# Row-blocked layout for the expert score buffer S, with the borrowed-buffer bookkeeping that follows, and a new loop and column order in the modulation matvec

A Trainium2 kernel in Tile, reviewed for correctness before it was run.

## The reference

~~~python
import jax, jax.numpy as jnp
from jax import lax
import numpy as np
D_MODEL = 2048
BATCH = 1
SEQ = 256
DEPTH = 1
D_MIX = D_MODEL
LRU_WIDTH = D_MIX // 2
CONF_WIDTH = D_MIX - LRU_WIDTH
LRU_HEADS = 8
LRU_HEAD_DIM = LRU_WIDTH // LRU_HEADS
LRU_CONV_WIDTH = 4
LRU_C = 8.0
CONF_GROUPS = 8
CONF_KERNEL = 31
IN_COLS = 2 * LRU_WIDTH + 2 * CONF_WIDTH
PEER_HEADS = 8
PEER_N_KEYS = 128
PEER_N_EXPERTS = PEER_N_KEYS * PEER_N_KEYS
PEER_TOPK = 16
PEER_QUERY_DIM = 256
PEER_HALF = PEER_QUERY_DIM // 2
PEER_BLOCK = 128
N_MOD = 6
EPS = 1e-6
kernel_name = "hymba_rglru_conformer_peer_block"
def rms_norm(x, g):
    xf = x.astype(jnp.float32)
    y = xf * lax.rsqrt(jnp.mean(xf * xf, axis=-1, keepdims=True) + EPS)
    return (y * g.astype(jnp.float32)).astype(x.dtype)
def layer_norm(x, g, b):
    xf = x.astype(jnp.float32)
    mu = jnp.mean(xf, axis=-1, keepdims=True)
    var = jnp.mean(jnp.square(xf - mu), axis=-1, keepdims=True)
    y = (xf - mu) * lax.rsqrt(var + EPS)
    return (y * g.astype(jnp.float32) + b.astype(jnp.float32)).astype(x.dtype)
def modulate(h, shift, scale):
    return h * (1.0 + scale[:, None, :]) + shift[:, None, :]
def causal_depthwise_conv(x, w, b):
    k = w.shape[0]
    y = lax.conv_general_dilated(
        x, w[:, None, :].astype(x.dtype), window_strides=(1,), padding=[(k - 1, 0)],
        dimension_numbers=('NWC', 'WIO', 'NWC'), feature_group_count=x.shape[-1])
    return y + b
def _linear_recurrence_combine(e1, e2):
    a1, b1 = e1
    a2, b2 = e2
    return a1 * a2, a2 * b1 + b2
def rg_lru(x, wa, ba, wx, bx, lam):
    bsz, seq, width = x.shape
    xh = x.reshape(bsz, seq, LRU_HEADS, LRU_HEAD_DIM)
    r = jax.nn.sigmoid(jnp.einsum('bshi,hij->bshj', xh, wa).reshape(bsz, seq, width) + ba)
    i = jax.nn.sigmoid(jnp.einsum('bshi,hij->bshj', xh, wx).reshape(bsz, seq, width) + bx)
    log_a = -LRU_C * jax.nn.softplus(-lam.astype(jnp.float32)) * r.astype(jnp.float32)
    a = jnp.exp(log_a)
    mult = jnp.sqrt(-jnp.expm1(2.0 * log_a))
    u = mult * (i * x).astype(jnp.float32)
    _, h = lax.associative_scan(_linear_recurrence_combine, (a, u), axis=1)
    return h.astype(x.dtype)
def hybrid_mixer(h, w_in, lru_conv_w, lru_conv_b, lru_wa, lru_ba, lru_wx, lru_bx, lru_lambda,
                 conf_dw_w, conf_dw_b, conf_ln_g, conf_ln_b, w_out):
    proj = h @ w_in
    lru_x, lru_g, conf_v, conf_g = jnp.split(
        proj, [LRU_WIDTH, 2 * LRU_WIDTH, 2 * LRU_WIDTH + CONF_WIDTH], axis=-1)
    xl = causal_depthwise_conv(lru_x, lru_conv_w, lru_conv_b)
    y_lru = rg_lru(xl, lru_wa, lru_ba, lru_wx, lru_bx, lru_lambda) * jax.nn.gelu(lru_g)
    z = conf_v * jax.nn.sigmoid(conf_g)
    z = causal_depthwise_conv(z, conf_dw_w, conf_dw_b)
    z = jax.nn.silu(layer_norm(z, conf_ln_g, conf_ln_b))
    return jnp.concatenate([y_lru, z], axis=-1) @ w_out
def peer_ffn(h, wq, subkeys, u_table, v_table):
    bsz, seq, d = h.shape
    t = bsz * seq
    hf = h.reshape(t, d)
    q = (hf @ wq).reshape(t, PEER_HEADS, 2, PEER_HALF)
    scores = jnp.einsum('thpd,hpnd->thpn', q.astype(jnp.float32), subkeys.astype(jnp.float32))
    s1, i1 = lax.top_k(scores[:, :, 0], PEER_TOPK)
    s2, i2 = lax.top_k(scores[:, :, 1], PEER_TOPK)
    cand = (s1[..., :, None] + s2[..., None, :]).reshape(t, PEER_HEADS, PEER_TOPK * PEER_TOPK)
    cs, ci = lax.top_k(cand, PEER_TOPK)
    row = jnp.take_along_axis(i1, ci // PEER_TOPK, axis=-1)
    col = jnp.take_along_axis(i2, ci % PEER_TOPK, axis=-1)
    expert_idx = row * PEER_N_KEYS + col
    gates = jax.nn.softmax(cs, axis=-1).astype(h.dtype)
    n_blk = t // PEER_BLOCK
    def expert_block(args):
        hb, ib, gb = args
        u = jnp.take(u_table, ib, axis=0)
        act = jnp.einsum('cd,chkd->chk', hb, u)
        w = gb * jax.nn.gelu(act)
        v = jnp.take(v_table, ib, axis=0)
        return jnp.einsum('chk,chkd->cd', w, v)
    out = lax.map(expert_block, (hf.reshape(n_blk, PEER_BLOCK, d),
                                 expert_idx.reshape(n_blk, PEER_BLOCK, PEER_HEADS, PEER_TOPK),
                                 gates.reshape(n_blk, PEER_BLOCK, PEER_HEADS, PEER_TOPK)))
    return out.reshape(bsz, seq, d)
def setup_inputs(seed: int = 0) -> dict:
    key = jax.random.key(seed)
    ks = jax.random.split(key, 26)
    f32 = jnp.float32
    nrm = lambda k, shape, s: jax.random.normal(k, shape, f32) * s
    gain = lambda k, n: 1.0 + 0.02 * jax.random.normal(k, (DEPTH, n), f32)
    u_a = jax.random.uniform(ks[14], (DEPTH, LRU_WIDTH), f32, 0.9, 0.999)
    s_l = u_a ** (1.0 / LRU_C)
    lru_lambda = jnp.log(s_l) - jnp.log1p(-s_l)
    return {
        "x": jax.random.normal(ks[0], (BATCH, SEQ, D_MODEL), f32),
        "c": jax.random.normal(ks[1], (BATCH, D_MODEL), f32),
        "w_mod": nrm(ks[2], (DEPTH, D_MODEL, N_MOD * D_MODEL), 0.2 * D_MODEL ** -0.5),
        "b_mod": nrm(ks[3], (DEPTH, N_MOD * D_MODEL), 0.02),
        "g_pre_mix": gain(ks[4], D_MODEL),
        "g_post_mix": gain(ks[5], D_MODEL),
        "g_pre_ffn": gain(ks[6], D_MODEL),
        "g_post_ffn": gain(ks[7], D_MODEL),
        "w_in": nrm(ks[8], (DEPTH, D_MODEL, IN_COLS), D_MODEL ** -0.5),
        "lru_conv_w": nrm(ks[9], (DEPTH, LRU_CONV_WIDTH, LRU_WIDTH), LRU_CONV_WIDTH ** -0.5),
        "lru_conv_b": nrm(ks[10], (DEPTH, LRU_WIDTH), 0.02),
        "lru_wa": nrm(ks[11], (DEPTH, LRU_HEADS, LRU_HEAD_DIM, LRU_HEAD_DIM), LRU_HEAD_DIM ** -0.5),
        "lru_ba": nrm(ks[12], (DEPTH, LRU_WIDTH), 0.02),
        "lru_wx": nrm(ks[13], (DEPTH, LRU_HEADS, LRU_HEAD_DIM, LRU_HEAD_DIM), LRU_HEAD_DIM ** -0.5),
        "lru_bx": nrm(ks[15], (DEPTH, LRU_WIDTH), 0.02),
        "lru_lambda": lru_lambda,
        "conf_dw_w": nrm(ks[16], (DEPTH, CONF_KERNEL, CONF_WIDTH), CONF_KERNEL ** -0.5),
        "conf_dw_b": nrm(ks[17], (DEPTH, CONF_WIDTH), 0.02),
        "conf_ln_g": gain(ks[18], CONF_WIDTH),
        "conf_ln_b": nrm(ks[19], (DEPTH, CONF_WIDTH), 0.02),
        "w_out": nrm(ks[20], (DEPTH, D_MIX, D_MODEL), D_MIX ** -0.5),
        "peer_wq": nrm(ks[21], (DEPTH, D_MODEL, PEER_HEADS * PEER_QUERY_DIM), D_MODEL ** -0.5),
        "peer_subkeys": nrm(ks[22], (DEPTH, PEER_HEADS, 2, PEER_N_KEYS, PEER_HALF), PEER_HALF ** -0.5),
        "peer_u": nrm(ks[23], (DEPTH, PEER_N_EXPERTS, D_MODEL), D_MODEL ** -0.5),
        "peer_v": nrm(ks[24], (DEPTH, PEER_N_EXPERTS, D_MODEL), PEER_HEADS ** -0.5),
    }
def reference(x, c, w_mod, b_mod, g_pre_mix, g_post_mix, g_pre_ffn, g_post_ffn, w_in,
              lru_conv_w, lru_conv_b, lru_wa, lru_ba, lru_wx, lru_bx, lru_lambda,
              conf_dw_w, conf_dw_b, conf_ln_g, conf_ln_b, w_out,
              peer_wq, peer_subkeys, peer_u, peer_v):
    c_act = jax.nn.silu(c)
    for l in range(DEPTH):
        mod = c_act @ w_mod[l] + b_mod[l]
        sh1, sc1, gt1, sh2, sc2, gt2 = jnp.split(mod, N_MOD, axis=-1)
        h = modulate(rms_norm(x, g_pre_mix[l]), sh1, sc1)
        y = hybrid_mixer(h, w_in[l], lru_conv_w[l], lru_conv_b[l], lru_wa[l], lru_ba[l],
                         lru_wx[l], lru_bx[l], lru_lambda[l], conf_dw_w[l], conf_dw_b[l],
                         conf_ln_g[l], conf_ln_b[l], w_out[l])
        x = x + gt1[:, None, :] * rms_norm(y, g_post_mix[l])
        h = modulate(rms_norm(x, g_pre_ffn[l]), sh2, sc2)
        y = peer_ffn(h, peer_wq[l], peer_subkeys[l], peer_u[l], peer_v[l])
        x = x + gt2[:, None, :] * rms_norm(y, g_post_ffn[l])
    return x
_drawn_inputs = setup_inputs
def setup_inputs(seed=0):
    import zlib
    import numpy as np
    out = dict(_drawn_inputs(seed))
    spreads = {}
    factors = {'g_pre_mix': 7.232,
     'g_post_mix': 6.913,
     'g_pre_ffn': 2.962,
     'g_post_ffn': 36.622,
     'lru_conv_b': 4.052,
     'lru_ba': 8.0,
     'lru_bx': 8.0,
     'conf_dw_b': 16.348,
     'conf_ln_g': 27.63,
     'conf_ln_b': 24.458}
    for name, (base, spread) in spreads.items():
        noise = np.random.default_rng([zlib.crc32(name.encode()), seed]).standard_normal(out[name].shape)
        drawn = base * np.exp(spread * noise) if base else spread * noise
        out[name] = __import__('jax').numpy.asarray(drawn.astype(out[name].dtype))
    for name, factor in factors.items():
        out[name] = (out[name] * factor).astype(out[name].dtype)
    return out
~~~

## The kernel before

This version passed the check below.

Parts that the change does not touch are left out, as marked.

~~~python
import itertools
import numpy as np
from contextlib import ExitStack
import concourse.bass as bass
import concourse.bacc as bacc
import concourse.tile as tile
from concourse import mybir
from concourse.bass_utils import run_bass_kernel_spmd
F32 = mybir.dt.float32
F32R = mybir.dt.float32r
I32 = mybir.dt.int32
U32 = mybir.dt.uint32
BF = mybir.dt.bfloat16
AF = mybir.ActivationFunctionType
OP = mybir.AluOpType
PSUM = bass.MemoryType.PSUM
DRAM = bass.MemoryType.DRAM
T = 256
D = 2048
KT = D // 128
W = 1024
CT = W // 128
CK = 31
LK = 4
NH = 8
NK = 128
TOPK = 16
NE = NK * NK
EPS = 1e-6
HP = 120
HPV = 40
NU = 16
DMAF = 1.0
LAG = 3
DOTS = 3
SLACK = 0
UG = 2
BURST = 1
AHEAD = 10
QPARTS = ((0, 6), (6, 12), (12, 16))
MANV = {mybir.EngineType.DVE}
RKB = 28
GTS = ((16,) * 8, (16,) * 7 + (8, 4, 4))
PAT = 0
KB = ((0, 1), (1, 3), (3, 6), (6, 9), (9, 12), (12, 14), (14, 16))
PRH = 1000
BST = (0,)
MIT = (1, 1, 0)
NPP = 1
NMISC = 2
GM = ("11010110", "11010110", "00111100", "10110010")
HPW = 0
VLAG = 3
KSPL = 6
CBE = "PA"
TLAG = 3
XUF = 4
ORDER = 1
WO = (1, 0)
MSTEP = (1, 0)
NFIRST = 10
NACC = 5
DU = 1536
KU = DU // 128
GU = D - DU
KSL = (6, 6, 4)
DV = 1536
GV = D - DV
UPARTS = ((0, 6), (6, 12))
PCOLS = {}
# ... lines 71 to 77 left out
NPC = _n
def build(nc, tc, A, stop=None):
    ctx = ExitStack()
    pool = lambda name, bufs=1, **kw: tc.tile_pool(name=name, bufs=bufs, **kw)
    keep = ctx.enter_context(pool("keep"))
    dram = ctx.enter_context(pool("dram", space=DRAM))
    def split(h, l, src, eng=None):
        nc.scalar.activation(h, src, AF.Copy)
        (eng or nc.vector).tensor_tensor(l, src, h, op=OP.subtract)
    ident = keep.tile([128, 128], F32, name="ident")
    iot = keep.tile([128, 128], F32, name="iot")
    identr = keep.tile([128, 128], F32R, name="identr")
    ipart = keep.tile([128, 1], F32, name="ipart")
    npart = keep.tile([128, 1], F32, name="npart")
    epsc = keep.tile([128, 1], F32, name="epsc")
    sel = keep.tile([128, 1], F32, name="sel")
    g2col = keep.tile([128, KT], F32, name="g2col")
    modc = keep.tile([128, 6, KT], F32, name="modc")
    bmc = keep.tile([128, 6 * KT], F32, name="bmc")
    gpf = keep.tile([128, KT], F32, name="gpf")
    cs32 = keep.tile([128, KT, 32], F32, name="cs32")
    ei = keep.tile([128, 2, NK], I32, name="ei")
    gt = keep.tile([128, 2, NK], F32, name="gt")
    tab = keep.tile([128, 1], F32, name="tab")
    actg = keep.tile([128, 2, NK], F32, name="actg")
    nc.gpsimd.iota(iot, pattern=[[1, 128]], base=0, channel_multiplier=0, allow_small_or_imprecise_dtypes=True)
    nc.gpsimd.iota(ipart, pattern=[[0, 1]], base=0, channel_multiplier=1, allow_small_or_imprecise_dtypes=True)
    nc.vector.tensor_scalar(ident, iot, ipart, None, op0=OP.is_equal)
    nc.vector.memset(epsc, EPS)
# ... lines 107 to 111 left out
    x1t = dram.tile([128, KT, T], F32, name="x1t")
    x1d = dram.tile([2, 128, D], F32, name="x1d")
    cold = dram.tile([2, 128, NK], BF, name="cold")
    g2d = dram.tile([KT, 128], F32, name="g2d")
    R = ctx.enter_context(pool("rf")).tile([128, RKB * 256], F32, name="R")
    slots = ctx.enter_context(pool("rh"))
    def slot(tag, kb, dt=F32):
        return slots.tile([128, kb * 256], dt, tag=tag, name=f"s{tag}")
    def view(v, shape, dt):
        if dt != F32 and dt != F32R:
            v = v.bitcast(dt)
        if len(shape) == 2:
# ... lines 124 to 150 left out
    p1 = ExitStack()
    p1p = p1.enter_context(pool("p1"))
    PF = Area(0, 76, p1p.tile([128, 76 * 256], F32, name="PF"))
    PR = Area(0, 52, p1p.tile([128, 52 * 256], F32R, name="PR"))
# ... lines 155 to 162 left out
    zc = yT[:, CT:, :]
    spare = [[v[:, a:a + 4, :].rearrange("p a b -> p (a b)").rearrange("p (k c) -> p k c", c=128) for a in at]
             for v, at in ((yT, (4,)), (yH, (8, 12)), (yL, (8, 12)))]
    zrow = PF.t(512, dt=BF)[:1]
    nc.gpsimd.memset(zrow, 0.0)
    ar = Area(0, RKB)
    prm = ar.t(NPC)
# ... lines 170 to 184 left out
    psA = ExitStack()
    pp = psA.enter_context(pool("pp", NPP, space=PSUM))
    pacc = psA.enter_context(pool("pacc", NACC, space=PSUM))
    pmisc = psA.enter_context(pool("pmisc", NMISC, space=PSUM))
    with tc.high_priority(offset=PRH):
        nc.sync.dma_start(prm, A["prm"])
    def col(name, i=None):
        a, b = PCOLS[name]
        return prm[:, a:b] if i is None else prm[:, a + i:a + i + 1]
    nc.vector.memset(onesD, 1.0 / D)
    nc.vector.memset(onesW, 1.0 / W)
    nc.scalar.activation(csil, col("c"), AF.Silu)
    nc.vector.tensor_copy(cs32, csil[:, :, None].to_broadcast([128, KT, 32]))
    nc.vector.tensor_copy(bmc, col("b_mod"))
    nc.vector.tensor_copy(gpf, col("g_post_ffn"))
    nc.vector.tensor_scalar(wdw, col("conf_dw_w"), 0.5, None, op0=OP.mult)
    nc.vector.tensor_scalar(hba[:, 0], col("lru_ba"), 0.5, None, op0=OP.mult)
    nc.vector.tensor_scalar(hba[:, 1], col("lru_bx"), 0.5, None, op0=OP.mult)
    wm = A["w_mod"]
    misc = lambda: pmisc.tile([128, 512], F32, name="misc")
    accum = lambda: pacc.tile([128, T], F32, name="acc")
    pick = lambda v: v.rearrange("p (j q) -> p j q", q=4)
    def modchunk(m, j):
        ps = pp.tile([128, 512], F32, name="modps")
        for a in range(4):
            t = wring()
            with tc.high_priority(offset=HP):
                nc.sync.dma_start(t, wm[a * 512:a * 512 + 512, m * D + j * 512:m * D + j * 512 + 512]
                                 .rearrange("(g p) n -> p g n", p=128))
            for g in range(4):
                nc.tensor.matmul(ps[32 * g:32 * g + 32, :], cs32[:, 4 * a + g, :], t[:, g, :], start=a == 0, stop=a == 3,
                                 tile_position=(0, 32 * g))
            if a < 3:
                yield
        s = modsR()
        nc.scalar.activation(s, ps, AF.Copy)
        tp = misc()
        for q in range(4):
            nc.tensor.matmul(tp[:, q:q + 1], s[:, 128 * q:128 * q + 128], sel, start=True, stop=True)
        nc.vector.tensor_tensor(modc[:, m, 4 * j:4 * j + 4], tp[:, :4], bmc[:, m * KT + 4 * j:m * KT + 4 * j + 4],
                                op=OP.add)
        yield
    def modfull(m, new, misc, ring, st, n, dma, k0=0, k1=KT):
        ps = new()
        for k in range(k0, k1):
            for a in range(0, D, n):
                t = ring()
                with tc.high_priority(offset=HP):
                    dma.dma_start(t, wm[k * 128:(k + 1) * 128, m * D + a:m * D + a + n])
                for b in range(0, n, 512):
                    g = (a + b) // 512
                    nc.tensor.matmul(ps[32 * g:32 * g + 32, :], cs32[:, k, :], t[:, b:b + 512], start=k == k0,
                                     stop=k == k1 - 1, tile_position=(0, 32 * g))
                if k < k1 - 1 or a + n < D:
                    yield
        s = st()
        nc.scalar.activation(s, ps, AF.Copy)
        tp = misc()
        for q in range(4):
            nc.tensor.transpose(tp[:, 128 * q:128 * q + 128], s[:, 128 * q:128 * q + 128], ident)
        nc.vector.tensor_tensor(pick(modc[:, m, :]), tp.rearrange("p (q j r) -> p j q r", q=4, r=32)[:, :, :, 0],
                                pick(bmc[:, m * KT:m * KT + KT] if k0 == 0 else modc[:, m, :]), op=OP.add)
        yield
    def inv_rms(ms):
        r = rsR()
        nc.scalar.activation(r, ms, AF.Sqrt, bias=epsc)
        nc.vector.reciprocal(r, r)
        return r
    def meansq(src, ones, n):
        ps = misc()
        for k in range(n):
            sq = sqR()
            nc.scalar.activation(sq, src(k), AF.Square)
            nc.tensor.matmul(ps[:, :T], ones, sq, start=k == 0, stop=k == n - 1)
        return ps[:, :T]
    for q in range(4):
        with tc.high_priority(offset=PRH):
            nc.sync.dma_start(xT[:, 4 * q:4 * q + 4, :], A["xT"][:, 4 * q:4 * q + 4, :])
    ms = meansq(lambda k: xT[:, k, :], onesD, KT)
    nc.scalar.activation(mx, ms, AF.Copy)
    rstd = inv_rms(ms)
    for q in range(4):
# ... lines 267 to 286 left out
    def hchunk(j):
        sl = slice(4 * j, 4 * j + 4)
        nc.vector.scalar_tensor_tensor(a1[:, sl], modc[:, 1, sl], 1.0, col("g_pre_mix")[:, sl], op0=OP.add, op1=OP.mult)
        for k in range(4 * j, 4 * j + 4):
            nc.vector.tensor_scalar(xn[:, k, :], xn[:, k, :], a1[:, k:k + 1], modc[:, 0, k:k + 1], op0=OP.mult, op1=OP.add)
            split(hH(k), hL(k), xn[:, k, :])
    KH = KT // 2
    def slab(ps, src, k0, k1, rh, rl, first, last):
        n = k1 - k0
        w, h, l = (x()[:, :n, :] for x in (fring, Hring, Lring))
        with tc.high_priority(offset=HP):
            nc.sync.dma_start(w, src[:, k0:k1, :])
            split(h, l, w)
        for k in range(k0, k1):
            nc.tensor.matmul(ps, h[:, k - k0, :], rh(k), start=first and k == k0, stop=False)
            nc.tensor.matmul(ps, h[:, k - k0, :], rl(k), start=False, stop=False)
        for k in range(k0, k1):
            nc.tensor.matmul(ps, l[:, k - k0, :], rh(k), start=False, stop=last and k == k1 - 1)
    mring = lambda: wring().rearrange("p a b -> p (a b)")
    mods = itertools.chain(*(modfull(m, lambda: pp.tile([128, 512], F32, name="modps"), misc, mring, modsR, D, nc.sync)
# ... lines 307 to 311 left out
    def begin(j, i):
        ct = (3, 2, 0, 1)[i % 4] * CT + i // 4
        if j == 0:
            if i % 2 == 0:
                begun[ct] = pacc.tile([128, 512], F32, name="acc")
                nc.tensor.matmul(begun[ct], zrow[:, :128], zrow, start=True, stop=False)
            else:
                begun[ct] = begun[ct - CT if i % 4 == 3 else ct + CT]
        slab(begun[ct][:, i % 2 * T:i % 2 * T + T], A["w_in"][ct], 4 * j, 4 * j + 4, hH, hL, False, j == 3 and i % 2 == 1)
# ... lines 321 to 434 left out
    GO = 4
    for g in range(0, KT, GO):
# ... lines 437 to 442 left out
        for i in range(GO):
            k = g + i
            to = [t() if k else v for t, v in zip((sqR, sqR, prR), sums)]
            nc.scalar.activation(to[0], pa[i], AF.Square)
            nc.scalar.activation(yT[:, k, :], pa[i], AF.Copy, scale=g1[:, k:k + 1])
            nc.scalar.activation(to[1], yT[:, k, :], AF.Square)
            nc.vector.tensor_tensor(to[2], yT[:, k, :], xT[:, k, :], op=OP.mult)
# ... lines 450 to 455 left out
    for i, ps in enumerate((pst[0][:, :T], pst[1][:, :T], pst[1][:, T:])):
        nc.tensor.matmul(ps, onesD, sums[i], start=True, stop=False)
        nc.tensor.matmul(ps, onesD, last[i], start=False, stop=True)
    mod2 = modfull(5, lambda: pp.tile([128, 512], F32, name="modps"), misc,
                   lambda: wring().rearrange("p a b -> p (a b)"), modsR, D, nc.sync, 0, KSPL)
# ... lines 461 to 465 left out
    def norm(a, b):
# ... lines 467 to 470 left out
        for k in range(a, b):
            nc.scalar.activation(yT[:, k, :], yT[:, k, :], AF.Identity, scale=a2[:, k:k + 1], bias=modc[:, 3, k:k + 1])
        nc.scalar.activation(hp[0][i][p], yT[s], AF.Copy)
    def low(a, b):
        s = (slice(None), slice(a, b))
# ... lines 476 to 507 left out
    if stop == 1:
        nc.sync.dma_start(A["dbg"][0], xT)
        nc.sync.dma_start(A["dbg"][1], yT)
        psA.close()
        p1.close()
        ctx.close()
        return
    psA.close()
    psB = ExitStack()
    HB = (GU + 511) // 512
    ph2 = psB.enter_context(pool("ph2", space=PSUM))
    pacc = psB.enter_context(pool("paccB", 5 - HB, space=PSUM))
    pmisc = psB.enter_context(pool("pmiscB", 1, space=PSUM))
    h2n = ph2.tile([128, 2, 512 * HB], F32, name="h2n")
    for tt in range(2):
        for q in range(KT - KU):
            nc.tensor.transpose(h2n[:, tt, 128 * q:128 * q + 128], yT[:, KU + q, tt * 128:tt * 128 + 128], ident)
    p1.close()
    S = ctx.enter_context(pool("sp")).tile([128, NK, T], F32, name="S")
    def rows(a, n):
        return S[:, a:a + n, :]
    def flat(a, n):
        return S[:, a:a + n, :].rearrange("p a b -> p (a b)")
    UW = UPARTS[0][1]
    ua = Area(0, RKB - 9)
    sb = Area(0, 12, slot("b", 12, F32R))
    uHr = sb.ring(2, UW, 128)
    uLr = sb.ring(2, UW, 128)
    gjR = ua.ring(1, GU, dt=BF)
    tk0 = ua.at / 256
    scR = ua.ring(2, 2, NK)
    vR, ixR, xfR = ua.ring(2, 2, TOPK), ua.ring(2, 2, TOPK, dt=U32), ua.ring(2, 2, TOPK)
    cdR, ceR = ua.ring(2, 60), ua.ring(2, 60)
    jkR = ua.ring(2, 60)
    csR, piR, pfR, efR, exR, nmR = (ua.ring(2, TOPK, dt=d) for d in (F32, U32, F32, F32, F32, F32))
    tk1 = ua.at / 256
    ufR = Area(RKB - 9, RKB).ring(3, UW * 128)
    guS = [ua.t(GU) for _ in range(int((ua.end - ua.at) // GU))]
    sub = kc(flat(0, 8))
    qring = Ring([rows(8, 2), rows(10, 2)])
    nc.sync.dma_start(sub, A["sub"])
    units = []
    dve = lambda n, ap=0, w=1.0: 69 + n * w / 0.96 + 61 * ap
    def topk(h, tt, s0):
        v, ix = vR(), ixR()
        for step in range(5):
            for a in range(2):
# ... lines 555 to 560 left out
                elif step == 3:
                    nc.vector.max(v[:, a, 8:16], s0[:, a, :])
                else:
                    nc.vector.max_index(ix[:, a, 8:16], v[:, a, 8:16], s0[:, a, :])
                yield dve(NK)
        xf = xfR()
        nc.scalar.activation(xf[:, 0, :], ix[:, 0, :], AF.Copy, scale=float(NK))
        nc.scalar.activation(xf[:, 1, :], ix[:, 1, :], AF.Copy)
        cd, ce = cdR(), ceR()
        for o, src in ((cd, v), (ce, xf)):
# ... lines 571 to 589 left out
        yield dve(60)
        nc.scalar.activation(pf, pi, AF.Copy)
        nm, ex = nmR(), exR()
        o = h * TOPK
        nc.scalar.activation(nm[:, 0:1], cs[:, 0:1], AF.Copy, scale=-1.0)
        nc.scalar.activation(ex, cs, AF.Exp, bias=nm[:, 0:1], accum_out=nm[:, 1:2])
        yield 0
        for k in range(TOPK):
            nc.vector.scalar_tensor_tensor(jkR(), iot[:, :60], pf[:, k:k + 1], ce, op0=OP.is_equal, op1=OP.mult,
                                           accum_out=ef[:, k:k + 1])
            if k % 2:
                yield 2 * dve(60, 1)
        nc.scalar.activation(ei[:, tt, o:o + TOPK], ef, AF.Copy)
        nc.vector.reciprocal(nm[:, 2:3], nm[:, 1:2])
        nc.scalar.activation(gt[:, tt, o:o + TOPK], ex, AF.Copy, scale=nm[:, 2:3])
        units.extend((tt, o + k) for k in range(TOPK))
        yield dve(8)
    tops, free, dots, gone, lent, late = [], list(guS), [], [], {}, []
    clock = [0, 0.0, 0.0]
    def gathers():
        while free and units and clock[2] > 0:
            clock[2] -= GU * 512 / 360
            g = free.pop(0)
            tt, s_ = units.pop(0)
            nc.gpsimd.indirect_dma_start(out=g, out_offset=None, in_=A["ug"],
                                         in_offset=bass.IndirectOffsetOnAxis(ap=ei[:, tt, s_:s_ + 1], axis=0))
            dots.append((g, tt, s_, clock[0]))
    def dot():
        g, tt, s_, _ = dots.pop(0)
        nc.vector.scalar_tensor_tensor(gjR(), g, 1.0, h2n[:, tt, :GU], op0=OP.mult, op1=OP.mult,
                                       accum_out=actg[:, tt, s_:s_ + 1])
        if not any(g is x for x in gone):
            free.append(g)
        return dve(GU)
    def retire(r):
        for at in [x for x in lent if r <= x < r + AHEAD]:
            g = lent.pop(at)
            gone.append(g)
            free[:] = [f for f in free if f is not g]
            late.append((at, g))
        for x in [x for x in late if x[0] <= r]:
            late.remove(x)
            while any(d[0] is x[1] for d in dots):
                dot()
    def lend(at):
        lent[at] = flat(at, UG)[:, :GU]
        free.append(lent[at])
    def fill(ns, load, pe):
        clock[0] += 1
        clock[1] += ns
        clock[2] = min(clock[2] + (pe - load) * DMAF, BURST * GU * 512 / 360)
        gathers()
        while clock[1] > 0:
            if tops and tops[0][0] + TLAG <= clock[0] and (clock[0] % DOTS or not (dots and dots[0][3] + LAG <= clock[0])):
                t = tops.pop(0)
                try:
                    clock[1] -= next(t[1])
                    tops.insert(min(1, len(tops)), t)
                except StopIteration:
                    gathers()
            elif dots and dots[0][3] + LAG <= clock[0]:
                clock[1] -= dot()
                gathers()
            else:
                clock[1] = 0.0
    def finish():
        for t in tops.pop(0)[1]:
            clock[1] -= t
        gathers()
    def piece(ps, src, k0, k1, end):
        n = (k1 - k0) * 128
        w = kc(ufR()[:, :n])
        uh, ul = uHr(), uLr()
        with tc.high_priority(offset=HP):
            nc.sync.dma_start(w, src[:, k0:k1, :])
            split(uh[:, :k1 - k0], ul[:, :k1 - k0], w)
        for k in range(k0, k1):
            nc.tensor.matmul(ps, uh[:, k - k0, :], hH(k), start=k == 0, stop=False)
            nc.tensor.matmul(ps, uh[:, k - k0, :], hL(k), start=False, stop=False)
        for k in range(k0, k1):
            nc.tensor.matmul(ps, ul[:, k - k0, :], hH(k), start=False, stop=k == end - 1)
    def room(k0, k1):
        n = (k1 - k0) * 128
        fill((k1 - k0) * 327 - dve(n) + SLACK, n * 512 / 360, (k1 - k0) * 327)
    urows = list(range(NK // 2, NK)) + list(range(NK // 2))
    state = {}
    def upiece():
        if "parts" not in state or not state["parts"]:
            state["r"] = r = urows.pop(0)
            state["parts"] = list(UPARTS)
            state["ps"] = accum()
            retire(r)
            if r == 60 - 3 * XUF - 4:
                ufR.aps = [v for v in ufR.aps if not any(v is w for w in more)] + last
        r, ps = state["r"], state["ps"]
        k0, k1 = state["parts"].pop(0)
        piece(ps, A["ud"][r], k0, k1, KU)
        if k1 == KU:
            nc.scalar.activation(S[:, r, :], ps, AF.Copy)
        room(k0, k1)
    for at in list(range(12, 60 - 3 * XUF - UG, UG)) + list(range(102, 129 - UG, UG)):
        lend(at)
    more = [flat(60 - 3 * i - 3, 3) for i in range(XUF)]
    with tc.manual_schedule(engines={mybir.EngineType.DVE}):
        for h in range(NH):
            if h != 1:
                n = 4 if h == 0 else 2
                cols = [accum() for _ in range(n)]
                for k0, k1 in QPARTS:
                    for a in range(n):
                        piece(cols[a], A["wq"][2 * h + a], k0, k1, KT)
                        room(k0, k1)
                qss = [qring() for _ in range(n // 2)]
                for a in range(n):
                    nc.scalar.activation(qss[a // 2][:, a % 2, :], cols[a], AF.Copy)
            qs = qss.pop(0)
            if h == 0:
# ... lines 707 to 709 left out
            for tt in range(2):
                ps = misc()
                for a in range(2):
                    nc.tensor.matmul(ps[:, 128 * a:128 * a + 128], qs[:, a, tt * 128:tt * 128 + 128],
                                     sub[:, 2 * h + a, :], start=True, stop=True)
                while len(tops) >= 2:
                    finish()
                sc = scR()
                nc.scalar.activation(sc, ps[:, :256].rearrange("p (a b) -> p a b", a=2), AF.Copy)
                tops.append((clock[0], topk(h, tt, sc)))
            for _ in range(NU):
                upiece()
        while tops:
            upiece()
    e2 = ei.rearrange("p a b -> p (a b)")
    ci, c16 = flat(60, 1).bitcast(I32), flat(61, 1).bitcast(BF)[:, :2 * NK]
    nc.vector.tensor_scalar(ci, e2, NK - 1, None, op0=OP.bitwise_and)
    nc.vector.tensor_copy(c16, ci)
    for tt in range(2):
        nc.sync.dma_start(cold[tt], c16[:, tt * 128:tt * 128 + 128])
    xa = Area(tk0, tk1)
    last = xa.ring(int(xa.end - xa.at) // (UW * 128), UW * 128).aps
    with tc.manual_schedule(engines={mybir.EngineType.DVE}):
        while urows or state["parts"]:
# ... lines 734 to 740 left out
    ra = Area(16, 18)
    ri, rf = ra.t(2 * NK, dt=I32), ra.t(2 * NK)
    nc.vector.tensor_scalar(ri, e2, 7, None, op0=OP.logical_shift_right)
    nc.vector.tensor_copy(rf, ri)
    for tt in range(2):
        ps = misc()
        for i, src in enumerate((rf[:, tt * 128:tt * 128 + 128], gt[:, tt, :], actg[:, tt, :])):
            nc.tensor.transpose(ps[:, 128 * i:128 * i + 128], src, ident)
        nc.scalar.activation(trs[tt], ps[:, :384].rearrange("p (a b) -> p a b", a=3), AF.Copy)
    nc.scalar.activation(tab, gt[:, 1, NK - 1:], AF.Gelu_apprx_tanh)
    psB.close()
    psM = ExitStack()
    pm = psM.enter_context(pool("pm", space=PSUM))
    pp = psM.enter_context(pool("ppM", space=PSUM))
    pG = psM.enter_context(pool("pG", 2, space=PSUM))
    pT = psM.enter_context(pool("pT", 2, space=PSUM))
    pW = psM.enter_context(pool("pW", 2, space=PSUM))
    va = Area(0, 10)
    wn = va.t(2, NK)
    og = va.t(2, GV)
    jk2 = va.t(128, dt=BF)
    ss = [va.t(4) for _ in range(2)]
# ... lines 763 to 768 left out
    TG = 4
    rawR = Ring(ta.ring(3, TG, NK, dt=BF).aps + ba.ring(3, TG, NK, dt=BF).aps)
    cbR = Ring([v for x in ("l2", "h2") for v in Area(0, 4, slot(x, 4, F32R)).ring(2, TG, NK).aps] + Area(0, 12, slot("b", 12, F32R)).ring(6, TG, NK).aps)
    held = {}
    la = [Area(0, 6, slot(x, 6)) for x in ("l0", "l1")]
# ... lines 774 to 776 left out
    def turn():
        for tt in range(2):
            for q in range(0, KT, 4):
                xi, xo = xiR(), xoR()
                nc.sync.dma_start(xi, x1t[:, q:q + 4, tt * 128:tt * 128 + 128])
                ps = pm.tile([128, 512], F32, name="pm")
                for i in range(4):
                    nc.tensor.transpose(ps[:, 128 * i:128 * i + 128], xi[:, i, :], ident)
                nc.scalar.activation(xo, ps, AF.Copy)
                nc.sync.dma_start(x1d[tt, :, 128 * q:128 * q + 512], xo)
                yield
    turns = turn()
    mst = va.t(512)
    mods = modfull(5, lambda: pp.tile([128, 512], F32, name="modps"), lambda: pm.tile([128, 512], F32, name="pm"), mr,
                   lambda: mst, 1024, nc.sync, KSPL)
    def extract(tt, t0, t1):
        tr, (aT, ge, wT) = trs[tt], wts[tt]
        for c0 in range(t0, t1, TG):
            if c0 >= 32 or tt:
                next(mods, None)
            if c0 + tt and (128 * tt + c0) % 28 == 0:
                next(turns, None)
            raw, cb = rawR(), cbR()
            held[tt, c0] = cb
            nc.sync.dma_start(raw, cold[tt, c0:c0 + TG, :].rearrange("t s -> (t s)")[None, :]
                              .to_broadcast([128, TG * NK]).rearrange("p (t s) -> p t s", t=TG))
            if c0 // TG % len(CBE) in [i for i, e in enumerate(CBE) if e == "A"]:
                nc.scalar.activation(cb, raw, AF.Abs, bias=npart)
                nc.scalar.activation(cb, cb.bitcast(F32), AF.Relu, scale=-1.0, bias=1.0)
            else:
                nc.gpsimd.tensor_scalar(cb, raw, ipart, None, op0=OP.is_equal)
            G = pG.tile([128, TG, 128], F32, name="G")
            for i in range(TG):
                nc.tensor.matmul(G[:, i, :], cb[:, i, :].bitcast(F32), S[:, :, tt * 128 + c0 + i], start=True, stop=True)
            for i in range(TG):
                tl = c0 + i
                nc.vector.scalar_tensor_tensor(jk2, iot, tr[:, 0, tl:tl + 1], G[:, i, :], op0=OP.is_equal,
                                               op1=OP.mult, accum_out=aT[:, tl:tl + 1])
        sl = slice(t0, t1)
        nc.vector.tensor_tensor(aT[:, sl], aT[:, sl], tr[:, 2, sl], op=OP.add)
        nc.scalar.activation(ge[:, sl], aT[:, sl], AF.Gelu_apprx_tanh)
        nc.vector.tensor_tensor(wT[:, sl], ge[:, sl], tr[:, 1, sl], op=OP.mult)
    def wbuild(tt, t0, t1):
        tr, (aT, ge, wT) = trs[tt], wts[tt]
        for b in range(t0, t1, TG):
            cb = held.pop((tt, b))
            Tp = pT.tile([128, TG, 128], F32R, name="T")
            for i in range(TG):
                nc.tensor.transpose(Tp[:, i, :], cb[:, i, :], identr)
            Bt = BtR()
            nc.scalar.activation(Bt, Tp.bitcast(F32), AF.Copy)
            Wp = pW.tile([128, TG, 128], F32, name="W")
            for i in range(TG):
                At = AtR()
                eng = nc.gpsimd if i >= TG - PAT else nc.vector
                eng.tensor_scalar(At, iot, tr[:, 0, b + i:b + i + 1], wT[:, b + i:b + i + 1], op0=OP.is_equal, op1=OP.mult)
                nc.tensor.matmul(Wp[:, i, :], Bt[:, i, :], At, start=True, stop=True)
            nc.scalar.activation(S[:, :, tt * 128 + b:tt * 128 + b + TG], Wp.rearrange("p t r -> p r t"), AF.Copy)
    prev = None
    for tt in range(2):
        t0 = 0
        for n in GTS[tt]:
            extract(tt, t0, t0 + n)
            if prev:
                wbuild(*prev)
            prev = (tt, t0, t0 + n)
            t0 += n
        ps = pm.tile([128, 512], F32, name="pm")
        nc.tensor.transpose(ps[:, :128], wts[tt][2], ident)
        nc.vector.tensor_copy(wn[:, tt, :], ps[:, :128])
    wbuild(*prev)
    for _ in mods:
        pass
    nc.vector.tensor_tensor(g2col, modc[:, 5, :], gpf, op=OP.mult)
    ps = pm.tile([128, 512], F32, name="pm")
    nc.tensor.transpose(ps[:KT, :128], g2col, ident)
    nc.scalar.activation(mst[:KT, :128], ps[:KT, :128], AF.Copy)
    nc.sync.dma_start(g2d, mst[:KT, :128])
    psM.close()
    vctx = ExitStack()
    pm = vctx.enter_context(pool("pmV", space=PSUM))
    out = [[vctx.enter_context(pool(f"po{i}{n}", space=PSUM)).tile([128, 512], F32, name=f"o{i}{n}")
            for n in range(DV // 512)] for i in range(2)]
    units = [(tt, s_) for tt in range(2) for s_ in range(NK)]
    sb = Area(0, 12, slot("b", 12, F32R))
    vHr = Ring([slot("l0", 6, F32R), sb.t(DV), slot("h0", 6, F32R)])
    vLr = Ring([slot("l1", 6, F32R), slot("h1", 6, F32R)])
    WR = sb.ring(3, 2, T)
    def wsplit(r, a=0, b=T):
        ww = WR() if a == 0 else wlast.pop(0)
        if b < T:
            wlast.append(ww)
        with tc.high_priority(offset=HPV):
            split(ww[:, 0, a:b], ww[:, 1, a:b], S[:, r, a:b], nc.gpsimd if b < T else None)
        return ww[:, 0, :], ww[:, 1, :]
    wlast = []
    gvs, asked = [v for x in ("h2", "l2") for v in Area(0, 4, slot(x, 4)).ring(2, GV).aps], []
    def vgather():
        tt, s_ = units.pop(0)
        g = gvs.pop(0)
        nc.gpsimd.indirect_dma_start(out=g, out_offset=None, in_=A["vg"],
                                     in_offset=bass.IndirectOffsetOnAxis(ap=ei[:, tt, s_:s_ + 1], axis=0))
        asked.append((g, tt, s_))
    def vadd():
        g, tt, s_ = asked.pop(0)
        if s_ == 0:
            nc.vector.tensor_scalar(og[:, tt, :], g, wn[:, tt, s_:s_ + 1], None, op0=OP.mult)
        else:
            nc.vector.scalar_tensor_tensor(og[:, tt, :], g, wn[:, tt, s_:s_ + 1], og[:, tt, :], op0=OP.mult, op1=OP.add)
        gvs.append(g)
    g2r = flat(16, 8)
    x1 = [flat(24 + 8 * tt, 8) for tt in range(2)]
    def vload(r, eng=None):
        v, vh, vl = vfR(), vHr(), vLr()
        with tc.high_priority(offset=HPV):
            nc.sync.dma_start(v, A["vd"][r])
            split(vh, vl, v, eng)
        return vh, vl
    def vmul(r, w, v, tts=(0, 1), ns=range(DV // 512)):
        (wh, wl), (vh, vl) = w, v
        for a, b in ((wh, vh), (wl, vh), (wh, vl)):
            for tt in tts:
                for n in ns:
                    nc.tensor.matmul(out[tt][n], a[:, tt * 128:tt * 128 + 128],
                                     b[:, 512 * n:512 * n + 512], start=r == 0 and a is wh and b is vh,
                                     stop=r == NK - 1 and b is vl)
    vs = [vload(r, nc.gpsimd) for r in range(2)]
    with tc.high_priority(offset=HPW):
        ws = [wsplit(r, 0, 128) for r in range(2)]
        for r in range(2):
            vmul(r, ws[r], vs[r], (0,))
    with tc.manual_schedule(engines=MANV):
# ... lines 909 to 911 left out
        for r in range(NK):
            if r < 2:
                vmul(r, ws[r], vs[r], (1,))
            else:
                v, w = vload(r), wnext
                if r < NK - 1:
                    wnext = wsplit(r + 1)
                if r < NK - 2:
                    vmul(r, w, v)
                else:
                    vs[r - NK], ws[r - NK] = v, w
                if r == NK - 1:
                    for tt in range(2):
                        for n in range(DV // 512):
                            for i in range(2):
                                vmul(r - 1 + i, ws[i], vs[i], (tt,), (n,))
            if r == 48:
                nc.sync.dma_start(g2r, g2d.rearrange("k c -> (k c)")[None, :].to_broadcast([128, D]))
                for tt in range(2):
                    nc.sync.dma_start(x1[tt], x1d[tt])
            if r == 8:
                nc.scalar.activation(tab, w[0][:, :1].bitcast(F32), AF.Sqrt, scale=0.0, bias=epsc)
            if r % 2 and r < 16:
                gvs.append(flat(r - 1, 2)[:, :GV])
            for _ in range(0 if r < VLAG else 3 if r < 3 * VLAG else 2):
                if asked:
                    vadd()
            while gvs and units and r < NK - 1:
                vgather()
    assert not units and not asked
    with tc.manual_schedule(engines=MANV):
        for tt in range(2):
            y = flat(48 + 8 * tt, 8)
            s = ss[tt]
            nc.scalar.activation(y[:, DV:], og[:, tt, :], AF.Square, accum_out=s[:, 3:4])
            for n in range(3):
                c = slice(512 * n, 512 * n + 512)
                nc.scalar.activation(y[:, c], out[tt][n], AF.Square, accum_out=s[:, n:n + 1])
            nc.vector.tensor_scalar(s[:, 3:4], s[:, 3:4], s[:, 0:1], s[:, 1:2], op0=OP.add, op1=OP.add)
            nc.vector.tensor_tensor(s[:, 3:4], s[:, 3:4], s[:, 2:3], op=OP.add)
            nc.scalar.activation(s[:, 3:4], s[:, 3:4], AF.Sqrt, bias=epsc, scale=1.0 / D)
            nc.vector.reciprocal(s[:, 3:4], s[:, 3:4])
            for n in (3, 0, 1, 2):
                c = slice(512 * n, 512 * n + 512)
                src = out[tt][n] if c.stop <= DV else og[:, tt, :]
                add = nc.vector.tensor_tensor if tt and n < 3 else nc.gpsimd.tensor_tensor
                if tt and n == 3:
                    nc.scalar.activation(y[:, c], src, AF.Copy, scale=s[:, 3:4])
                    nc.gpsimd.tensor_tensor(y[:, c], y[:, c], g2r[:, c], op=OP.mult)
                else:
                    nc.vector.scalar_tensor_tensor(y[:, c], src, s[:, 3:4], g2r[:, c], op0=OP.mult, op1=OP.mult)
                add(y[:, c], y[:, c], x1[tt][:, c], op=OP.add)
                nc.sync.dma_start(A["out"][tt * 128:tt * 128 + 128, c], y[:, c])
    vctx.close()
    ctx.close()
def arrays(i):
    c_ = np.ascontiguousarray
    def cols(v):
        return v.reshape(-1, 128).T
    def slabs(w):
        n = w.shape[1] // 128
        return c_(w.reshape(w.shape[0] // 128, 128, n, 128).transpose(2, 1, 0, 3))
    prm = np.concatenate([cols(i[n][0]) if i[n][0].ndim == 1 else cols(i[n][0].reshape(-1)) for n in PCOLS], axis=1)
    return {
        "prm": c_(prm),
        "xT": c_(i["x"][0].T.reshape(KT, 128, T).transpose(1, 0, 2)),
# ... lines 978 to 981 left out
        "wax": c_(np.stack([i["lru_wa"][0], i["lru_wx"][0]], axis=2)),
        "sub": c_(i["peer_subkeys"][0].reshape(2 * NH, NK, 128).transpose(2, 0, 1)),
        "ud": c_(i["peer_u"][0][:, :DU].reshape(NK, NK, KU, 128).transpose(0, 3, 2, 1)),
        "ug": c_(i["peer_u"][0][:, DU:]),
        "vd": c_(i["peer_v"][0][:, :DV].reshape(NK, NK, DV)),
        "vg": c_(i["peer_v"][0][:, DV:]),
    }
def kernel(**inputs):
    arrs = arrays({k: np.asarray(v) for k, v in inputs.items()})
    nc = bacc.Bacc("TRN2", target_bir_lowering=False, num_devices=1)
    A = {k: nc.dram_tensor(f"in_{k}_dram", v.shape, F32, kind="ExternalInput").ap() for k, v in arrs.items()}
    A["out"] = nc.dram_tensor("out_0_dram", (T, D), F32, kind="ExternalOutput").ap()
    with tile.TileContext(nc) as tc:
        build(nc, tc, A)
    res = run_bass_kernel_spmd(nc, [{f"in_{k}_dram": v for k, v in arrs.items()}], core_ids=[0])
    return np.asarray(res.results[0]["out_0_dram"]).reshape(1, T, D)
~~~

## The change

S now stores eight expert rows interleaved per token (`[128, NK // RB, T, RB]`). The per-token matmul in `extract` then touches runs of eight contiguous floats instead of single floats 256 apart, and the write in `wbuild` follows the new layout. Whole-row accesses become stride-8 accesses through `srow`. Code that borrows dead parts of S as scratch now gives up or receives memory a whole block at a time. Separately, `modfull` loads a quarter of each tile from each of the four 512-column groups, so that every tile feeds all four PE column groups, also when tiles are 1024 wide.

~~~diff
--- before.py
+++ after.py
@@ -36,8 +36,9 @@
 SLACK = 0
 UG = 2
 BURST = 1
 AHEAD = 10
+RB = 8
 QPARTS = ((0, 6), (6, 12), (12, 16))
 MANV = {mybir.EngineType.DVE}
 RKB = 28
 GTS = ((16,) * 8, (16,) * 7 + (8, 4, 4))
@@ -225,17 +226,19 @@
                                 op=OP.add)
         yield
     def modfull(m, new, misc, ring, st, n, dma, k0=0, k1=KT):
         ps = new()
-        for k in range(k0, k1):
-            for a in range(0, D, n):
+        for a in range(0, D, n):
+            for k in range(k0, k1):
                 t = ring()
                 with tc.high_priority(offset=HP):
-                    dma.dma_start(t, wm[k * 128:(k + 1) * 128, m * D + a:m * D + a + n])
-                for b in range(0, n, 512):
-                    g = (a + b) // 512
-                    nc.tensor.matmul(ps[32 * g:32 * g + 32, :], cs32[:, k, :], t[:, b:b + 512], start=k == k0,
-                                     stop=k == k1 - 1, tile_position=(0, 32 * g))
+                    dma.dma_start(t.rearrange("p (g c) -> p g c", g=4),
+                                  wm[k * 128:(k + 1) * 128, m * D:m * D + D]
+                                  .rearrange("p (g c) -> p g c", g=4)[:, :, a // 4:(a + n) // 4])
+                for g in range(4):
+                    nc.tensor.matmul(ps[32 * g:32 * g + 32, a // 4:(a + n) // 4], cs32[:, k, :],
+                                     t[:, g * n // 4:(g + 1) * n // 4], start=k == k0, stop=k == k1 - 1,
+                                     tile_position=(0, 32 * g))
                 if k < k1 - 1 or a + n < D:
                     yield
         s = st()
         nc.scalar.activation(s, ps, AF.Copy)
@@ -522,13 +525,16 @@
     for tt in range(2):
         for q in range(KT - KU):
             nc.tensor.transpose(h2n[:, tt, 128 * q:128 * q + 128], yT[:, KU + q, tt * 128:tt * 128 + 128], ident)
     p1.close()
-    S = ctx.enter_context(pool("sp")).tile([128, NK, T], F32, name="S")
+    S = ctx.enter_context(pool("sp")).tile([128, NK // RB, T, RB], F32, name="S")
+    Sf = S.rearrange("p b t r -> p (b t r)")
+    def srow(r):
+        return S[:, r // RB, :, r % RB]
+    def flat(a, n):
+        return Sf[:, a * T:(a + n) * T]
     def rows(a, n):
-        return S[:, a:a + n, :]
-    def flat(a, n):
-        return S[:, a:a + n, :].rearrange("p a b -> p (a b)")
+        return flat(a, n).rearrange("p (a b) -> p a b", b=T)
     UW = UPARTS[0][1]
     ua = Area(0, RKB - 9)
     sb = Area(0, 12, slot("b", 12, F32R))
     uHr = sb.ring(2, UW, 128)
@@ -621,13 +627,13 @@
         if not any(g is x for x in gone):
             free.append(g)
         return dve(GU)
     def retire(r):
-        for at in [x for x in lent if r <= x < r + AHEAD]:
+        for at in [x for x in lent if r <= x - x % RB < r + AHEAD]:
             g = lent.pop(at)
             gone.append(g)
             free[:] = [f for f in free if f is not g]
-            late.append((at, g))
+            late.append((at - at % RB, g))
         for x in [x for x in late if x[0] <= r]:
             late.remove(x)
             while any(d[0] is x[1] for d in dots):
                 dot()
@@ -684,9 +690,9 @@
         r, ps = state["r"], state["ps"]
         k0, k1 = state["parts"].pop(0)
         piece(ps, A["ud"][r], k0, k1, KU)
         if k1 == KU:
-            nc.scalar.activation(S[:, r, :], ps, AF.Copy)
+            nc.scalar.activation(srow(r), ps, AF.Copy)
         room(k0, k1)
     for at in list(range(12, 60 - 3 * XUF - UG, UG)) + list(range(102, 129 - UG, UG)):
         lend(at)
     more = [flat(60 - 3 * i - 3, 3) for i in range(XUF)]
@@ -806,9 +812,10 @@
             else:
                 nc.gpsimd.tensor_scalar(cb, raw, ipart, None, op0=OP.is_equal)
             G = pG.tile([128, TG, 128], F32, name="G")
             for i in range(TG):
-                nc.tensor.matmul(G[:, i, :], cb[:, i, :].bitcast(F32), S[:, :, tt * 128 + c0 + i], start=True, stop=True)
+                nc.tensor.matmul(G[:, i, :].rearrange("p (b r) -> p b r", r=RB), cb[:, i, :].bitcast(F32),
+                                 S[:, :, tt * 128 + c0 + i, :], start=True, stop=True)
             for i in range(TG):
                 tl = c0 + i
                 nc.vector.scalar_tensor_tensor(jk2, iot, tr[:, 0, tl:tl + 1], G[:, i, :], op0=OP.is_equal,
                                                op1=OP.mult, accum_out=aT[:, tl:tl + 1])
@@ -830,9 +837,10 @@
                 At = AtR()
                 eng = nc.gpsimd if i >= TG - PAT else nc.vector
                 eng.tensor_scalar(At, iot, tr[:, 0, b + i:b + i + 1], wT[:, b + i:b + i + 1], op0=OP.is_equal, op1=OP.mult)
                 nc.tensor.matmul(Wp[:, i, :], Bt[:, i, :], At, start=True, stop=True)
-            nc.scalar.activation(S[:, :, tt * 128 + b:tt * 128 + b + TG], Wp.rearrange("p t r -> p r t"), AF.Copy)
+            nc.scalar.activation(S[:, :, tt * 128 + b:tt * 128 + b + TG, :],
+                                 Wp.rearrange("p t (b r) -> p b t r", r=RB), AF.Copy)
     prev = None
     for tt in range(2):
         t0 = 0
         for n in GTS[tt]:
@@ -866,9 +874,9 @@
         ww = WR() if a == 0 else wlast.pop(0)
         if b < T:
             wlast.append(ww)
         with tc.high_priority(offset=HPV):
-            split(ww[:, 0, a:b], ww[:, 1, a:b], S[:, r, a:b], nc.gpsimd if b < T else None)
+            split(ww[:, 0, a:b], ww[:, 1, a:b], srow(r)[:, a:b], nc.gpsimd if b < T else None)
         return ww[:, 0, :], ww[:, 1, :]
     wlast = []
     gvs, asked = [v for x in ("h2", "l2") for v in Area(0, 4, slot(x, 4)).ring(2, GV).aps], []
     def vgather():
@@ -930,10 +938,10 @@
                 for tt in range(2):
                     nc.sync.dma_start(x1[tt], x1d[tt])
             if r == 8:
                 nc.scalar.activation(tab, w[0][:, :1].bitcast(F32), AF.Sqrt, scale=0.0, bias=epsc)
-            if r % 2 and r < 16:
-                gvs.append(flat(r - 1, 2)[:, :GV])
+            if r % RB == RB - 1 and r < 16:
+                gvs.extend(flat(r - RB + 1 + i, 2)[:, :GV] for i in range(0, RB, 2))
             for _ in range(0 if r < VLAG else 3 if r < 3 * VLAG else 2):
                 if asked:
                     vadd()
             while gvs and units and r < NK - 1:
~~~

## The check

The check is the build for the chip, then a run in the instruction-level simulator with its race detector on. The run must end, and the outputs must be finite and agree with the reference within bounds. The ways it can end:

A. it passes
B. a data race: two accesses to the same memory (SBUF, PSUM or DRAM) that nothing orders, a PSUM bank conflict among them
C. a semaphore race: a wait that different increments can meet, or an increment or clear that is not ordered with a wait and can change what the wait sees
D. deadlock or hang: instructions wait on each other for ever, whether the build finds the cycle, the simulator stops, or the run times out
E. NaN or inf turns up in an output or on the way
F. wrong values: finite, but they differ from the reference by more than the check allows
G. a read of memory that was never written or still holds another tile's data, or an access out of bounds
H. the build refuses the kernel: no space, an operand or instruction that the hardware rules do not allow, or a check of the builder such as low-precision accumulation
I. the chip stops the program with an error

## The review, before the run

**Borrowed S memory, U phase (highest risk).** Writing row r through `S[:, r // RB, :, r % RB]` now touches all of flat units 8*(r//8) to 8*(r//8)+7. Every scratch view in S must therefore be dead when the first row of its block is written. Rows run 64..127, then 0..63.
- `sub` is flat(0,8), block 0. Its last reader is the h=7 score matmul. 8 heads × NU=16 pieces at two per row consume exactly rows 64..127, so row 0 comes after that matmul.
- `qring` is units 8..11, block 1. It is first overwritten at row 8, as before.
- Lent buffers at 102..126 have bases 96..120, and those at 12..44 have bases 8..40. `r <= x - x % RB < r + AHEAD` withdraws each one up to nine rows before its block. Base 8 is caught at r=0. The `late` entry carries the base, so pending dots are forced before the block's first write. Each `at` is even and two units long, so no lent buffer straddles blocks.
- `late.remove(x)` now meets tuples with equal first members. The matching entries are removed in list order, so the identity match comes first and two views are never compared.
- `more` covers units 48..59, whose first block starts at 48. It leaves `ufR` at r = 60-12-4 = 44, four rows before row 48 is written. That margin is four rows as before and is enough in program order.
- `ci` and `c16` sit at units 60 and 61, first hit by row 56. The copy to `cold` is emitted before the second loop.

All of these are views of the single tile S. Tile therefore orders the strided row writes against the flat readers.

**Borrowed S memory, V phase.** At r=7 the code frees units 0..7, and rows 0..8 have been split by then. At r=15 it frees units 8..15, with rows up to 16 split. `g2r` and `x1` use blocks 2 to 4 at r=48, and `y` uses blocks 6 and 7 after the loop.

The count must meet `assert not units and not asked`:
- There are four initial slots. Adds are three per trip for r=3..8 (18) and two per trip for r=9..127 (238), 256 in total, exactly the number of units.
- With four slots, `asked` is 4 before each group of three adds, so the later arrival of the extra slots starves no add.
- By r=126, up to 12 + 254 slots have been available, so every gather has been issued.

**extract and wbuild.** The G matmul reads `S[:, :, t, :]` as [16,8] into `G[:, i, :]` split as (b r), so column 8b+r is row 8b+r and still matches `iot`. The wbuild source `"p t (b r) -> p b t r"` and its destination are both [128,16,4,8]. That is three free dimensions beside the partition, which fits the access pattern the Trainium skill's SBUF page describes. The largest step is 2048 elements, within 16 bits. Tokens stay disjoint, so a wbuild of earlier tokens does not touch tokens still to be read.

**modfull.** With n=D the loop is unchanged in effect. With n=1024, a=0 fills columns 0..255 of each quadrant and a=1024 fills 256..511. A `start` at k==k0 clears the written-bits of the whole bank × quadrant (Trainium skill, PSUM page). With `a` outermost, the first half has finished all its k before the second `start`. Its data stays and is only read afterwards. With k outermost the same column split would have lost partial sums.

The source slice `[:, :, a // 4:(a + n) // 4]` matches `t[:, g * n // 4:(g + 1) * n // 4]`. The generator makes as many steps as before: 20 are needed in the middle phase, which makes about 56 `next(mods, None)` calls.

**Space, initialisation, numerics.** S is still 128 KiB per partition. Every row is written before `extract`. Each product and accumulation order over k is kept.

**Least trusted place.** The block-rounded `retire`/`late` logic, together with the four-row margin of `more`, deserves the least trust. A smaller doubt is whether the builder accepts the three-dimensional matmul and activation patterns.

A 0.90, B 0.02, C 0.005, D 0.01, E 0.005, F 0.025, G 0.01, H 0.02, I 0.005

Forecast: A.

## The result

The version passed the check. It also gave the right result on a Trainium2 chip.

## Which parts matter

Each of these was run through the same check:

- the change without its part at lines 810 to 834 (from `nc.tensor.matmul(G[:, i, :], cb[:, i, :].bitcast(F32), S[:, :, tt * 12`) of the kernel before: gave wrong values ("output 0 (1, 256, 2048): relative error 1.124e+00 (under 2e-2 is asked for); farthest at (0, 9, 651): 37.11149978637695 for -37.86726760864258")

## Why

The version passed the check and gave the right result on a chip. One part was tested by leaving it out; the rest is explained by reading the code.

**The per-token accesses, decided by a run.** Without the part at lines 810 to 834, which holds both the G matmul and the write in `wbuild`, the kernel built and gave wrong values (relative error 1.124). The run does not separate the two statements, but reading them does.
- On the new tile the old operand `S[:, :, tt * 128 + c0 + i]` leaves the last dimension whole. It is the same [16, 8] set in the same order as the new operand, so G should be unchanged.
- The old write pairs `"p t r -> p r t"`, ordered row then token, with a destination ordered block, token, row within block. Both have 512 elements per partition.
- If elements pair in linear order, position 1 carries row 0 of token 1 and lands at token 0, row 1. Equal counts let such a permutation through.
- The new `"p t (b r) -> p b t r"` gives both sides the same order.

**Borrowed memory in the U phase.** A write through `srow(r)` now strides over the whole eight-unit block.
- `r <= x - x % RB < r + AHEAD` withdraws a lent buffer before its block starts. `late.append((at - at % RB, g))` forces its pending dots before the block's first row.
- With the old rule, the buffer at 102 would have its dots forced only at row 102, while row 96 already writes into its units. A dot still pending after that write would read scores in place of part of its gathered data (not run).
- The lowest `more` view starts at unit 48, in the block that row 48 opens. It leaves `ufR` at r = 44.
- `sub` lies in block 0. Its last read is emitted in head 7, when 112 pieces have filled rows 64 to 119, so row 0 comes later.

All of these are views of one tile, so Tile orders the overlapping accesses. The bookkeeping only has to put uses and overwrites in the right program order.

**Borrowed memory in the V phase.** `if r % RB == RB - 1 and r < 16` frees a block once its eight rows have been split: row 7 is split at r = 6, row 15 at r = 14. Had the old condition stayed, `flat(0, 2)` would be freed at r = 1. That range now holds tokens 0 to 63 of rows 0 to 7, so gathers would overwrite rows not yet split. Tile would order those accesses, so the likely outcome is wrong values, not a race (not run).

The gather counts still close. There are 18 + 238 = 256 adds for 256 units, and 12 + 254 slots are available by r = 126.

**`modfull`.** With n = 1024 each quadrant now receives two column halves, each with its own `start=k == k0`. A start clears the written-bits of the bank in that quadrant and keeps the data. With `for a` outermost, the first half is complete before the second start. With k outermost, the second start would make the next matmul on the first half overwrite its first partial product (not run).

**What is not settled.** No run isolates the `retire` rule, the V-phase release or the loop order in `modfull`. The lines where the `more` views join `ufR`, and those that set the first `wnext`, are not printed above.

## On a chip

A simulator pass alone would leave open whether silicon keeps the first column half of `modfull` when the second `start` clears the bank's bits. The Trainium skill's PSUM page reports that only bits are cleared on trn2, and the chip run shown gave the right result. Nothing shown says whether the new layout is faster.

## The review in hindsight

The forecast was right. The deciding step was to treat each row write as touching "flat units 8*(r//8) to 8*(r//8)+7" and then to check the borrowed views against that footprint: in the U phase against the first row written in their block, in the V phase against the split of the rows stored there. The `modfull` argument also named the loop order that keeps the partial sums.

On `wbuild`, the review compared the dimension order of both sides and not merely the element count. The run with lines 810 to 834 left as they were does not separate this write from the G matmul, but read with the code it points to this write, where equal counts are not enough.

There is one real gap. For `ci` and `c16` the review names row 56 as the first to hit them and says that the copy to `cold` is emitted before the second loop, but it says nothing of the rows written before that copy. The first region ends with `while tops:` and `upiece()`, which writes rows from 0 upward before `ci` is written if any `tops` are left after head 7. The new layout moves the limit there from row 60 to row 56. The review did not bound how many rows that loop consumes. The pass is consistent with the limit being kept.

The least trusted place, the block rounding in `retire`, was a fair choice by reading. The only part shown by a run to matter is the per-token one.

## What to carry to other kernels

When a buffer's layout is interleaved, check every copy for the order of its dimensions on both sides. The run with the old accesses left in shows that such a mismatch can build and end in wrong values. Recompute the lifetime of every borrowed view from the new footprint of a write, since one row now touches a whole block. When two column ranges of one PSUM bank and quadrant each have a start flag, finish the first range's accumulation before the second range starts.
